# Transformer layer: paged forgetting attention, gated delta rule, product-key experts, embedding gate

A Trainium2 kernel in raw Bass, and a series of changes to it. Each change is traced through the code, then its result is given.

The sync queue streams weight units from DRAM into a four-slot ring `WR` and counts them on `w_loaded[j]`. TensorE turns each unit into a numbered job that writes PSUM bank `n % 4` and raises `pe_job`; ScalarE or VectorE then reads the bank and raises `evac[n % 4]`, which must reach the count of job `n - 4` before the bank is written again. The GPSIMD queue loads convolution and recurrent state, builds mask tiles and stores several outputs. Nearly all on-chip data lives in one SBUF tensor, `arena`, whose regions such as `SC`, `PT`, `PG` and `AB` are reused from phase to phase. Hand-written semaphores are the only order between queues.

## The inputs

The reference program's inputs, by name, type and shape:

~~~text
x_prompt: float32 [1, 256, 2048]
x_sample: float32 [8, 1, 2048]
p_prompt: float32 [1, 1, 256, 256]
p_sample: float32 [1, 8, 1, 256]
cache_fox_k: float32 [1, 80, 128, 8, 128]
cache_fox_v: float32 [1, 80, 128, 8, 128]
cache_fox_logf: float32 [1, 80, 128, 8]
state_gdn: float32 [1, 8, 8, 128, 128]
state_conv: float32 [1, 8, 3, 3072]
page_table: int32 [8, 8]
norm_mix_g: float32 [1, 2048]
w_in: float32 [1, 2048, 11288]
fox_f_bias: float32 [1, 8]
fox_q_norm: float32 [1, 128]
fox_k_norm: float32 [1, 128]
gdn_conv_w: float32 [1, 4, 3072]
gdn_a_log: float32 [1, 8]
gdn_dt_bias: float32 [1, 8]
gdn_norm_g: float32 [1, 128]
w_up_fox: float32 [1, 1024, 2048]
w_up_gdn: float32 [1, 1024, 2048]
w_out: float32 [1, 2048, 2048]
norm_ffn_g: float32 [1, 2048]
peer_w_q: float32 [1, 2048, 2048]
peer_sub_keys: float32 [1, 8, 2, 128, 128]
peer_u: float32 [1, 16384, 2048]
peer_v: float32 [1, 16384, 2048]
norm_ple_g: float32 [1, 2048]
w_ple: float32 [1, 256, 2048]
w_ple_gate: float32 [1, 2048, 2048]
~~~

## The kernel

This version passes the check below. Parts that the changes do not touch are left out, as marked.

~~~python
from contextlib import ExitStack
import numpy as np
import concourse.bass as bass
from concourse import mybir
ALU = mybir.AluOpType
ACT = mybir.ActivationFunctionType
AX = mybir.AxisListType
F32 = mybir.dt.float32
I32 = mybir.dt.int32
U32 = mybir.dt.uint32
P = 128
D_MODEL = 2048
KT = D_MODEL // P
SEQ, NS = 256, 8
T = SEQ + NS
NH = 8
PAGES = 8
POOL = 80
PEER_K = 16
N_KEYS = 128
PLE_KT = 2
EPS = 1e-6
SCALE = 128 ** -0.5
NEG = -1e30
BIGNEG = -3e38
LEVELS = 7
RING = 4
HALF = N_KEYS // 2
PGW = NH * P + NH
EG = 4
W_PHASES = [("A", 56), ("gates", 32), ("up", 16), ("out", 16), ("wq", 16), ("u", 128), ("ple", 16)]
JOB_LIST = [("norm0", 1), ("A", 56), ("small", 1), ("fqk", 16), ("gqk", 16), ("cum", 1), ("bc", 1), ("fvt", 4),
# ... lines 33 to 41 left out
JOB = {}
# ... lines 43 to 46 left out
RS_JOB = [JOB["route"] + o for o in (0, 4, 9)]
IDX_JOB = [JOB["route"] + o for o in (8, 13, 14)]
C_ID, C_ONE, C_UPI, C_LOW, C_IOTA, C_INV, C_CAUS, C_ZERO = 0, 128, 256, 384, 512, 640, 1536, 1920
# ... lines 50 to 68 left out
G_MIX, G_FFN, G_PLE, G_FQ, G_FK, G_GN, G_CONV, G_BIAS, G_ALOG, G_END = 0, 16, 32, 48, 49, 50, 51, 147, 171, 179
def build(nc, xT, pT, wd, vd, wsmall, wple, subk, kx, vx, state, convst, params, consts, ptab,
          o_x, o_k, o_v, o_lf, o_sp, o_ss, o_cs):
    with ExitStack() as ctx:
        NF = 53100
        arena = ctx.enter_context(nc.sbuf_tensor("arena", [P, NF], F32))
        ptb = ctx.enter_context(nc.sbuf_tensor("ptb", [1, NS * PAGES], I32))
        ps = ctx.enter_context(nc.psum_tensor("ps", [P, 8, 512], F32))
        top = [0]
        def take(n):
            a = top[0]
            top[0] += n
            assert top[0] <= NF, top[0]
            return a
        def at(a, n, p=P):
            return arena[0:p, a:a + n]
        CST = take(C_END)
        PAR = take(G_END)
        XT = take(KT * T)
        HT = take(KT * T)
        WR = take(RING * D_MODEL)
        small_base = take(820)
        BIG = top[0]
        PT = take(56 * T)
        OT = take(2 * NH * T)
        PG = take(8 * PGW)
        SC = take(6144)
        BIG_END = NF
# ... lines 97 to 108 left out
        def stake(n):
            a = st_top[0]
            st_top[0] += n
            assert st_top[0] <= small_base + 820, st_top[0] - small_base
            return a
        LGB = stake(72)
        EXS = stake(48)
        BEG = stake(16)
        BCS = stake(256)
        QS = stake(64)
        KS = stake(64)
        VS = stake(64)
        NEGM = stake(16)
        SUMS = stake(16)
        DEL = stake(64)
        ALE = stake(8)
        PSF = stake(64)
        lgb = at(LGB, 72).rearrange("p (c k) -> p c k", c=3)
        SMX, SMU, SMY, SMZ, SMZ2, SMP = (SC + 5184 + 72 * i for i in range(6))
        CST_ST = SC + 3100
        CACC, CSAMP, CPROD, CCOPY = SC + 1500, SC + 2012, SC + 2204, SC + 2396
        WH = BIG
        VR = WH + HALF * T
        AB = VR + EG * D_MODEL
        IDX = AB + 2 * EG * T
        OHA = IDX + 3 * T
        OHB = OHA + 2 * 8 * HALF
        assert OHB + 2 * 8 * P <= BIG_END, OHB + 2 * 8 * P
        QT = BIG
        SK = QT + 16 * T
        RS = SK + 16 * P
        RS2 = RS + 2048
        CA = RS2 + 2048
        CA2 = CA + 2048
        SV = CA2 + 2048
        SI = SV + 256
        SIF = SI + 256
        CV = SIF + 256
        CI = CV + 128
        CSA = CI + 128
        CSB = CSA + 128
        CFA = CSB + 128
        CFB = CFA + 128
        RES = CFB + 128
        RSM = RES + 384
        assert RSM + 32 <= VR + EG * D_MODEL, (RSM, VR)
        GPL = BIG
        WPL = BIG + 16 * T
        PTI = WPL + PLE_KT * D_MODEL
        TMP = PTI + PLE_KT * T
        GT = PT
        MT = SC
        TMU = PT + 40 * T
        def sem(name):
            return ctx.enter_context(nc.semaphore(name))
# ... lines 164 to 202 left out
        def wait_done(eng, n):
            eng.wait_ge(pe_job, n + 1)
        def wait_evac(eng, n):
            eng.wait_ge(evac[n % 4], n // 4 + 1)
        def claim(pe, n):
            if n >= 4:
                wait_evac(pe, n - 4)
        def bank(n):
            return ps[:, n % 4, :]
        class Chain:
            def __init__(self, eng, s):
                self.eng, self.s, self.n = eng, s, 0
            def __call__(self, ins):
                self.n += 1
                ins.then_inc(self.s, 1)
                self.eng.wait_ge(self.s, self.n)
        def unit_job(n):
            for name, count in W_PHASES:
                if n < count:
                    if name == "gates":
                        return JOB["gates0"] + n if n < 16 else JOB["gates1"] + n - 16
                    if name == "u":
                        return JOB["u0"] + n if n < 64 else JOB["u1"] + n - 64
                    return JOB[name] + n
                n -= count
# ... lines 228 to 234 left out
        def _(sp):
# ... lines 236 to 240 left out
            def load_w(n, j):
                sp.dma_start(wr(j), wd[n]).then_inc(w_loaded[j], 16)
            def dyn_w(n, j):
                sp.dma_start(wr(j), wd[bass.ds(n, 1)].rearrange("o p c -> (o p) c")).then_inc(w_loaded[j], 16)
            def peel(n0):
                for j in range(RING):
                    if n0 + j >= RING:
                        sp.wait_ge(pe_job, unit_job(n0 + j - RING) + 1)
                    load_w(n0 + j, j)
            def loop(n0, its):
                peel(n0)
                with sp.Fori(1, its) as it:
                    for j in range(RING):
                        sp.wait_ge(pe_job, it * 4 + (unit_job(n0) - 3 + j))
                        dyn_w(it * 4 + (n0 + j), j)
            loop(W0["A"], 14)
            sp.wait_ge(pt_in, 16)
            def load_page(src, s, j):
                r = sp.value_load(ptb[0:1, bass.ds(s * PAGES + j, 1)], min_val=0, max_val=POOL - 1)
                dst = page(j) if src is kx else page(j)[:, 0:NH * P]
                sp.dma_start(dst, src[bass.ds(r, 1)].rearrange("o p c -> (o p) c")).then_inc(pg_loaded[j], 16)
            for part, src in ((0, kx), (1, vx)):
                g0 = W0["gates"] + 16 * part
                for half in range(2):
                    for j in (2 * half, 2 * half + 1):
                        sp.wait_ge(pe_job, unit_job(g0 + j - RING) + 1)
                        load_w(g0 + j, j)
                    for j in range(PAGES):
                        if part == 0 and half == 0:
                            if j == 0:
                                sp.wait_ge(state_saved, 16 * NS)
                        else:
                            sp.wait_ge(page_done, 64 * part + 8 * half + j - 7)
                        load_page(src, half, j)
                with sp.Fori(1, 4) as it:
                    for half in range(2):
                        for j in (2 * half, 2 * half + 1):
                            sp.wait_ge(pe_job, it * 4 + (unit_job(g0) - 3 + j))
                            dyn_w(it * 4 + (g0 + j), j)
                        for j in range(PAGES):
                            sp.wait_ge(page_done, it * 16 + (64 * part + 8 * half + j - 7))
                            load_page(src, it * 2 + half, j)
            loop(W0["up"], 4)
            loop(W0["out"], 4)
            sp.wait_ge(mt_ready, 1)
            sp.dma_start(at(SK, 16 * P), subk).then_inc(sk_in, 16)
            loop(W0["wq"], 4)
            def v_load(g, j):
                sp.dma_start(at(VR + j * D_MODEL, D_MODEL), g).then_inc(v_loaded[j], 16)
            for half in range(2):
                u0 = W0["u"] + 64 * half
                peel(u0)
                for j in range(EG):
                    if half == 0:
                        wait_evac(sp, IDX_JOB[2])
                    else:
                        sp.wait_ge(y_done, 16 * 16)
                    v_load(vd[64 * half + j], j)
                with sp.Fori(1, 16) as it:
                    for j in range(RING):
                        sp.wait_ge(pe_job, it * 4 + (unit_job(u0) - 3 + j))
                        dyn_w(it * 4 + (u0 + j), j)
                    sp.wait_ge(y_done, it * 16 + 256 * half)
                    for j in range(EG):
                        v_load(vd[bass.ds(it * 4 + (64 * half + j), 1)].rearrange("o p c -> (o p) c"), j)
            loop(W0["ple"], 4)
            for q in range(4):
                sp.wait_ge(fin_ready, 4 * q + 4)
                sp.dma_start(o_x[:, 4 * q * T:(4 * q + 4) * T], at(XT + 4 * q * T, 4 * T)).then_inc(out_dma, 16)
            sp.wait_ge(out_dma, 16 * 4)
            sp.wait_ge(lf_saved, 16)
            sp.wait_ge(cs_saved, 16)
            sp.wait_ge(kv_saved, 32)
            sp.wait_ge(sp_saved, 16)
            sp.wait_ge(state_saved, 16 * NS)
        @block.tensor
        def _(pe):
            mm = nc.tensor.matmul
            def norm(r):
                n = JOB[f"norm{r}"]
                claim(pe, n)
                if r == 0:
                    pe.wait_ge(c_in, 16)
                pe.wait_ge(sq_ready, r + 1)
                for k in range(KT):
                    last = mm(bank(n)[:, 0:T], ones, blk(SC, k), start=(k == 0), stop=(k == KT - 1))
                last.then_inc(pe_job, 1)
            def dense_unit(it, jb, u0, j, src3, kts=range(KT), out_bank=None):
                n = jb + j
                pe.wait_ge(w_loaded[j], it * 16 + 16 * ((u0 + j) // 4 + 1))
                if n >= 4 or not isinstance(it, int):
                    pe.wait_ge(evac[n % 4], it + n // 4)
                for k in range(KT):
                    last = mm(bank(n)[:, 0:T], wr(j)[:, k * P:(k + 1) * P], src3[:, k, :],
                              start=(k == 0), stop=(k == KT - 1))
                last.then_inc(pe_job, 1)
            def dense(name, its, src3, u0=None, jb=None):
                u0 = W0[name] if u0 is None else u0
                jb = JOB[name] if jb is None else jb
                with pe.Fori(0, its) as it:
                    for j in range(RING):
                        dense_unit(it, jb, u0, j, src3)
            norm(0)
            pe.wait_ge(ht_ready, 1)
            dense("A", 14, ht3)
            n = JOB["small"]
            claim(pe, n)
            pe.wait_ge(ws_in, 16)
            for c, m in ((0, P), (1, P), (2, NS)):
                for k in range(KT):
                    last = mm(bank(n)[0:m, c * 24:c * 24 + 24], ht3[:, k, c * P:c * P + m],
                              at(SC + 4224 + k * 24, 24), start=(k == 0), stop=(k == KT - 1))
            last.then_inc(pe_job, 1)
            def block_norm(name, count, c0):
                for b in range(count):
                    n = JOB[name] + b
                    claim(pe, n)
                    pe.wait_ge(bsq_ready, c0 + b + 1)
                    mm(bank(n)[:, 0:T], ones, at(SC + (b % 2) * T, T), start=True, stop=True).then_inc(pe_job, 1)
            block_norm("fqk", 16, 0)
            block_norm("gqk", 16, 16)
            n = JOB["cum"]
            claim(pe, n)
            pe.wait_ge(gates_ready, 1)
            g2 = lgb[:, 0:2, 8:16]
            for q, lhs in enumerate((upi, low, ones)):
                last = mm(bank(n)[:, 16 * q:16 * q + 16].rearrange("p (c h) -> p c h", c=2), lhs, g2, start=True, stop=True)
# ... lines 368 to 381 left out
            wait_evac(pe, JOB["fvt"] + 3)
            pe.wait_ge(bn_ready, 32)
            for h in range(NH):
                n = JOB["fs"] + h
# ... lines 386 to 389 left out
                b = bank(n)
                mm(b[:, 0:P], q[:, 0:P], k[:, 0:P], start=True, stop=False)
                mm(b[:, 0:P], upi, lfl(0), start=False, stop=True)
                mm(b[:, P:2 * P], q[:, P:2 * P], k[:, 0:P], start=True, stop=False)
                mm(b[:, P:2 * P], ones, lfl(0), start=False, stop=False)
                mm(b[:, P:2 * P], upi, lfl(2), start=False, stop=True)
                mm(b[:, 2 * P:3 * P], q[:, P:2 * P], k[:, P:2 * P], start=True, stop=False)
                mm(b[:, 2 * P:3 * P], upi, lfl(1), start=False, stop=True).then_inc(pe_job, 1)
            for h in range(NH):
                n = JOB["fpt"] + h
# ... lines 400 to 405 left out
            for g in range(4):
# ... lines 407 to 409 left out
                for i in range(2):
# ... lines 411 to 413 left out
                    mm(b[:, 0:P], vn(h, 0), pt_(0), start=True, stop=True)
                    mm(b[:, P:2 * P], vn(h, 0), pt_(1), start=True, stop=False)
                    last = mm(b[:, P:2 * P], vn(h, 1), pt_(2), start=False, stop=True)
                last.then_inc(pe_job, 1)
            B1, B2, B3 = SC, SC + 2048, SC + 4096
            B4, B5, B6 = PT, PT + 2048, PT + 4096
            pair = lambda base, h, c: at(base + (2 * h + c) * P, P)
            wait_evac(pe, JOB["fo"] + 3)
# ... lines 422 to 521 left out
            for g in range(4):
# ... lines 523 to 526 left out
                for i in range(2):
                    h = 2 * g + i
                    b = bank(n)[:, i * 256:i * 256 + 256]
                    mm(b[:, 0:P], pair(B6, h, 0), pair(B5, h, 0), start=True, stop=True)
                    mm(b[:, P:2 * P], at(B1 + 1024 + h * P, P), pt3[:, 24 + h, P:2 * P], start=True, stop=False)
                    last = mm(b[:, P:2 * P], pair(B6, h, 1), pair(B5, h, 1), start=False, stop=True)
                last.then_inc(pe_job, 1)
            for g in range(2):
                n = JOB["gs2"] + g
                claim(pe, n)
                for i in range(4):
                    h = 4 * g + i
                    last = mm(bank(n)[:, i * P:(i + 1) * P], pair(B3, h, 1), pair(B6, h, 1), start=True, stop=True)
                last.then_inc(pe_job, 1)
            n = JOB["sg1"]
            claim(pe, n)
            for s in range(NS):
                pe.wait_ge(st_loaded[s], 16)
                for h in range(NH):
                    c = (s * NH + h) * 2
                    last = mm(bank(n)[:, c:c + 2], page(s)[:, h * P:(h + 1) * P],
                              pt3[:, 24 + h:33 + h:8, SEQ + s], start=True, stop=True)
            last.then_inc(pe_job, 1)
            for name, srcs in (("sgk", None), ("sgd", DEL)):
                for g in range(2):
                    n = JOB[name] + g
                    claim(pe, n)
                    if srcs is not None:
                        pe.wait_ge(del_ready, 1)
                    for i in range(4):
                        h = 4 * g + i
                        src = pt3[:, 32 + h, SEQ:T] if srcs is None else at(DEL + h * NS, NS)
                        last = nc.tensor.transpose(bank(n)[0:NS, i * P:(i + 1) * P], src, ident)
# ... lines 560 to 572 left out
            def k_pages(s):
                for j in range(PAGES):
                    pe.wait_ge(pg_loaded[j], s * 16 + 16)
                    for h in range(NH):
                        mm(score[:, bass.ds(s * 64 + (j * 8 + h), 1)], page(j)[:, h * P:(h + 1) * P],
                           arena[:, bass.ds(s + (QS + h * NS), 1)], start=False, stop=False, skip_group_check=True)
                    lf = page(j)[:, NH * P:PGW]
                    last = mm(score[:, bass.ds(s * 64 + j * 8, 8)], low, lf, start=False, stop=False, skip_group_check=True)
                    if j:
                        last = mm(score[:, bass.ds(s * 64, 8 * j)].rearrange("p (a b) -> p a b", b=8), ones,
                                  lf.unsqueeze(1).broadcast_to([P, j, 8]), start=False, stop=False, skip_group_check=True)
                    last.then_inc(page_done, 1)
            def v_pages(s):
                for j in range(PAGES):
                    pe.wait_ge(pg_loaded[j], s * 16 + 144)
                    for h in range(NH):
                        last = mm(attn[:, bass.ds(s + h * NS, 1)], page(j)[:, h * P:(h + 1) * P],
                                  arena[:, bass.ds(s * 64 + (SC + j * 8 + h), 1)], start=False, stop=False, skip_group_check=True)
                    last.then_inc(page_done, 1)
            with pe.Fori(0, 4) as it:
                for half in range(2):
                    for j in (2 * half, 2 * half + 1):
                        dense_unit(it, JOB["gates0"], W0["gates"], j, ht3)
                    k_pages(it * 2 + half)
            n = JOB["smt"]
# ... lines 598 to 607 left out
            mm(bank(n)[:, 0:64], ones, at(SC + 1200, 64), start=True, stop=True).then_inc(pe_job, 1)
            with pe.Fori(0, 4) as it:
                for half in range(2):
                    for j in (2 * half, 2 * half + 1):
                        dense_unit(it, JOB["gates1"], W0["gates"] + 16, j, ht3)
                    v_pages(it * 2 + half)
            pe.wait_ge(of_ready, 1)
            with pe.Fori(0, 4) as it:
                for j in range(RING):
                    n = JOB["up"] + j
                    pe.wait_ge(w_loaded[j], it * 16 + 16 * ((W0["up"] + j) // 4 + 1))
                    pe.wait_ge(evac[n % 4], it + n // 4)
                    for half in range(2):
# ... lines 621 to 632 left out
            def key_scores(c):
                m = P if c < 2 else NS
                for g in range(4):
                    n = RS_JOB[c] + g
                    claim(pe, n)
                    for i in range(4):
                        hp = 4 * g + i
                        last = mm(bank(n)[0:m, i * P:(i + 1) * P], at(QT + hp * T + c * P, m), at(SK + hp * P, P),
                                  start=True, stop=True)
                    last.then_inc(pe_job, 1)
            def turn_results(c):
                m = P if c < 2 else NS
                n = IDX_JOB[c]
                claim(pe, n)
                pe.wait_ge(res_ready, c + 1)
                for i in range(3):
                    last = nc.tensor.transpose(bank(n)[:, i * P:i * P + m], at(RES + i * P, P, m), cst(C_ID, m, m))
                last.then_inc(pe_job, 1)
# ... lines 651 to 656 left out
            for half in range(2):
                wb, ub, g0 = JOB[f"wb{half}"], JOB[f"u{half}"], 16 * half
                def weights_of(it, j):
                    n = wb + j
                    pe.wait_ge(oha_ready, it * 4 + (33 * half + j + 1))
                    pe.wait_ge(ohb_ready, it * 4 + (33 * half + j + 1))
                    pe.wait_ge(evac[n % 4], it + n // 4)
                    for t in range(8):
                        last = mm(bank(n)[:, t * HALF:(t + 1) * HALF], at(OHB + (j % 2) * 8 * P + t * P, P),
                                  at(OHA + (j % 2) * 8 * HALF + t * HALF, HALF), start=True, stop=True)
                    last.then_inc(pe_job, 1)
# ... lines 668 to 671 left out
                def scores(it):
                    for j in range(RING):
                        dense_unit(it, ub, W0["u"] + 64 * half, j, ht3)
                def outputs(it, buf):
                    for d in range(KT):
                        pe.wait_ge(y_added, it * 16 + (256 * half + d + 1))
                        for j in range(EG):
                            if d == 0:
                                pe.wait_ge(v_loaded[j], it * 16 + 16 * (g0 + 1))
                                pe.wait_ge(a_blk, it * 4 + (4 * g0 + j + 1))
                            last = mm(ps[:, 4 + d % 4, 0:T], at(VR + j * D_MODEL + d * P, P),
                                      at(AB + (buf * EG + j) * T, T), start=(j == 0), stop=(j == EG - 1))
                        last.then_inc(y_done, 1)
# ... lines 685 to 704 left out
        def _(act):
            A = nc.scalar.activation
            self_ = Chain(act, ach)
            def norm(r):
                if r == 0:
                    act.wait_ge(x_in, 16)
                else:
                    act.wait_ge((x1_ready, x2_ready)[r - 1], 1)
                A(at(SC, KT * T), at(XT, KT * T), ACT.Square).then_inc(sq_ready, 1)
                n = JOB[f"norm{r}"]
                wait_done(act, n)
                if r == 0:
                    act.wait_ge(c_in, 16)
                A(at(SC + 4608, T), bank(n)[:, 0:T], ACT.Sqrt, bias=eps, scale=1.0 / D_MODEL).then_inc(evac[n % 4], 1)
            def each_block(name, its, func, base, jb=None, b0=0):
                jb = JOB[name] if jb is None else jb
                with act.Fori(0, its) as it:
                    for j in range(RING):
                        n = jb + j
                        act.wait_ge(pe_job, it * 4 + (n + 1))
                        A(arena[:, bass.ds(it * (4 * T) + (base + (b0 + j) * T), T)], bank(n)[:, 0:T],
                          func).then_inc(evac[n % 4], 1)
# ... lines 727 to 732 left out
            def block_norm(name, count, c0, src, scale_bias):
                def square(b):
                    if b >= 2:
                        wait_done(act, JOB[name] + b - 2)
                    A(at(SC + (b % 2) * T, T), src(b), ACT.Square).then_inc(bsq_ready, 1)
                for b in range(2):
                    square(b)
                for b in range(count):
                    n = JOB[name] + b
                    wait_done(act, n)
                    if c0 + b >= 2:
                        act.wait_ge(bn_ready, c0 + b - 1)
                    sc, bi = scale_bias(b)
                    A(at(SC + (2 + b % 2) * T, T), bank(n)[:, 0:T], ACT.Sqrt, bias=bi, scale=sc).then_inc(evac[n % 4], 1)
                    if b + 2 < count:
                        square(b + 2)
            wait_done(act, JOB["small"])
            block_norm("fqk", 16, 0, lambda b: blk(PT, b), lambda b: (1.0, eps128) if b < 8 else (1.0 / P, eps))
            for b in range(24):
                act.wait_ge(conv_acc, b + 1)
                if b == 0:
                    act.wait_ge(conv_copied, 1)
                A(pt3[:, 24 + b, 0:SEQ], at(CACC + (b % 2) * SEQ, SEQ), ACT.Silu).then_inc(conv_out, 1)
            act.wait_ge(convs_ready, 1)
            A(pt3[:, 24:48, SEQ:T], at(CSAMP, 192).rearrange("p (b s) -> p b s", s=NS), ACT.Silu).then_inc(conv_out, 1)
            A(at(PT + 48 * T, 8 * T), at(PT + 48 * T, 8 * T), ACT.Silu).then_inc(conv_out, 1)
            act.wait_ge(conv_out, 26)
            block_norm("gqk", 16, 16, lambda b: blk(PT, 24 + b), lambda b: (float(P), eps128) if b < 8 else (1.0, eps))
# ... lines 761 to 775 left out
            for g in range(4):
                n = JOB["fo"] + g
                wait_done(act, n)
                A(ot3[:, 2 * g:2 * g + 2, 0:SEQ], bank(n).rearrange("p (h t) -> p h t", h=2), ACT.Copy).then_inc(evac[n % 4], 1)
            act.wait_ge(kv_saved, 32)
            act.wait_ge(qs_copied, 3)
            B1, B2, B3 = SC, SC + 2048, SC + 4096
            B4, B5, B6 = PT, PT + 2048, PT + 4096
            for h in range(NH):
                n = JOB["gdk"] + 2 * h
# ... lines 786 to 793 left out
            for name, dst in (("gu", B6), ("gw", B1), ("gs1", B1 + 1024)):
                for g in range(4 if name == "gu" else 2):
                    n = JOB[name] + g
                    wait_done(act, n)
                    if name == "gw" and g == 0:
                        wait_done(act, JOB["gu"] + 3)
                    A(at(dst + g * 512, 512), bank(n), ACT.Copy).then_inc(evac[n % 4], 1)
# ... lines 801 to 814 left out
            for s in range(NS):
                act.dma_start(o_ss[s], page(s)[:, 0:NH * P]).then_inc(state_saved, 16)
            act.wait_ge(og_ready, 1)
            act.wait_ge(sp_saved, 16)
# ... lines 819 to 826 left out
            for c in range(3):
                m = P if c < 2 else NS
                for g in range(4):
                    n = RS_JOB[c] + g
                    wait_done(act, n)
                    if c and g == 0:
                        act.wait_ge(res_ready, c)
                    A(at(RS + 512 * g, 512, m), bank(n)[0:m, :], ACT.Copy).then_inc(evac[n % 4], 1)
# ... lines 835 to 837 left out
            for half in range(2):
                wb, ub, g0 = JOB[f"wb{half}"], JOB[f"u{half}"], 16 * half
                if half:
                    act.wait_ge(a_blk, 64)
                else:
                    wait_evac(act, IDX_JOB[2])
                def weights_of(it, j):
                    n = wb + j
                    act.wait_ge(pe_job, it * 4 + (n + 1))
                    A(wh3[:, bass.ds(it * 32 + 8 * j, 8), :], bank(n).rearrange("p (t a) -> p t a", t=8),
                      ACT.Copy).then_inc(evac[n % 4], 1)
                with act.Fori(0, 8) as it:
                    for j in range(4):
                        weights_of(it, j)
                weights_of(8, 0)
                def gelu(it, buf, first=False):
                    for j in range(RING):
                        n = ub + j
                        act.wait_ge(pe_job, it * 4 + (n + 1))
                        if j == 0 and not first:
                            act.wait_ge(y_done, it * 16 + (256 * half - 16))
                        A(at(AB + (buf * EG + j) * T, T), bank(n)[:, 0:T], ACT.Gelu).then_inc(evac[n % 4], 1)
                gelu(0, 0, first=(half == 0))
                gelu(1, 1)
                with act.Fori(1, 8) as i2:
                    for b in range(2):
                        gelu(i2 * 2 + b, b)
            norm(2)
            each_block("ple", 4, ACT.Sigmoid, GPL)
        @block.gpsimd
        def _(pool):
            pc = Chain(pool, pch)
            wait_done(pool, JOB["norm0"])
            pool.dma_start(at(CST_ST, 576), convst).then_inc(cs_in, 16)
            for s in range(NS):
                pool.dma_start(page(s)[:, 0:NH * P], state[s]).then_inc(st_loaded[s], 16)
            pool.wait_ge(bn_ready, 16)
            pool.dma_start(o_k, at(PT + 8 * T, 8 * T)).then_inc(kv_saved, 16)
            pool.dma_start(o_v, at(PT + 16 * T, 8 * T)).then_inc(kv_saved, 16)
            pool.wait_ge(gates_ready, 1)
            pool.dma_start(o_lf, lgb[:, :, 0:8]).then_inc(lf_saved, 16)
            pool.wait_ge(conv_copied, 1)
            pool.dma_start(o_cs, at(CCOPY, 24 * 27)).then_inc(cs_saved, 16)
            pool.wait_ge(gates_ready, 1)
            wait_evac(pool, JOB["A"] + 55)
            for h in range(NH):
                if h >= 2:
                    wait_done(pool, JOB["fs"] + h - 2)
                for i, (c, m) in enumerate(((0, low), (1, low), (1, ones))):
                    nc.gpsimd.tensor_scalar(at(OT + (h % 2) * 384 + i * P, P), m, lgb[:, c, h:h + 1], 1.0,
                                            ALU.mult, ALU.mult).then_inc(lfl_ready, 1)
            pool.wait_ge(kv_saved, 32)
            pool.wait_ge(qs_copied, 3)
            wait_done(pool, JOB["fo"] + 3)
            for h in range(NH):
                if h >= 2:
                    wait_done(pool, JOB["gdk"] + 2 * h - 4)
                for c in range(2):
                    nc.gpsimd.tensor_scalar(at(OT + 8 * T + (h % 2) * 256 + c * P, P), low, lgb[:, c, 8 + h:9 + h], 1.0,
                                            ALU.mult, ALU.mult).then_inc(lfl_ready, 1)
            B2, B3, B4 = SC + 2048, SC + 4096, PT
            for base in (B3, B4):
                nc.gpsimd.tensor_copy(at(base, 2048).rearrange("p (a b) -> p a b", b=P),
                                      ident.unsqueeze(1).broadcast_to([P, 16, P])).then_inc(t_init, 1)
            wait_done(pool, JOB["gw"] + 1)
            for h in range(NH):
                nc.gpsimd.tensor_scalar(at(B2 + h * P, P), ones, lgb[:, 1, 8 + h:9 + h], 1.0,
                                        ALU.mult, ALU.mult).then_inc(gb_ready, 1)
            pool.wait_ge(s2_ready, 8)
            pool.dma_start(o_sp, at(SC + 1024, 1024)).then_inc(sp_saved, 16)
            pool.wait_ge(y_done, 512)
            pool.dma_start(at(WPL, PLE_KT * D_MODEL), wple).then_inc(ple_in, 16)
            pool.dma_start(at(PTI, PLE_KT * T), pT).then_inc(ple_in, 16)
        @block.vector
        def _(dve):
            V = nc.vector
            ch = Chain(dve, dch)
            def norm(r, gain):
                n = JOB[f"norm{r}"]
                wait_evac(dve, n)
                rt = at(SC + 4608, T)
                ch(V.reciprocal(rt, rt))
                if r == 0:
                    dve.wait_ge(p_in, 16)
                for k in range(KT):
                    last = V.scalar_tensor_tensor(out=ht3[:, k, :], in0=xt3[:, k, :], scalar=par(gain + k), in1=rt,
                                                  op0=ALU.mult, op1=ALU.mult)
                last.then_inc(ht_ready, 1)
            for b in range(4):
                dve.sem_inc(y_added, 1)
            norm(0, G_MIX)
            smx = at(SMX, 72).rearrange("p (c k) -> p c k", c=3)
# ... lines 930 to 955 left out
            y3 = y.rearrange("p (c k) -> p c k", c=3)
            V.tensor_scalar(lgb[:, :, 0:8], pl3[:, :, 0:8], -1.0, None, ALU.mult).then_inc(dch, 1)
            ch.n += 1
            ch(V.scalar_tensor_tensor(out=lgb[:, :, 8:16], in0=pl3[:, :, 8:16], scalar=-1.0,
                                      in1=at(ALE, 8).unsqueeze(1).broadcast_to([P, 3, 8]), op0=ALU.mult, op1=ALU.mult))
            ch(V.tensor_scalar(y3[:, :, 16:24], y3[:, :, 16:24], 1.0, None, ALU.add))
            V.reciprocal(lgb[:, :, 16:24], y3[:, :, 16:24]).then_inc(gates_ready, 1)
            def block_norm(name, count, c0, src, factor, extra=None):
                for b in range(count):
                    n = JOB[name] + b
                    wait_evac(dve, n)
                    rt = at(SC + (2 + b % 2) * T, T)
                    ch(V.reciprocal(rt, rt))
                    x = src(b)
                    ins = V.scalar_tensor_tensor(out=x, in0=x, scalar=factor(b), in1=rt, op0=ALU.mult, op1=ALU.mult)
                    if extra is None:
                        ins.then_inc(bn_ready, 1)
                    else:
                        ch(ins)
                        V.tensor_tensor(x, x, extra(b), ALU.mult).then_inc(bn_ready, 1)
            block_norm("fqk", 16, 0, lambda b: blk(PT, b), lambda b: par(G_FQ if b < 8 else G_FK))
            dve.wait_ge(bn_ready, 16)
            for dst, b0 in ((QS, 0), (KS, 8), (VS, 16)):
                V.tensor_copy(at(dst, 64).rearrange("p (h s) -> p h s", s=NS), pt3[:, b0:b0 + 8, SEQ:T]).then_inc(qs_copied, 1)
            dve.wait_ge(cs_in, 16)
            st4 = at(CST_ST, 576).rearrange("p (b s j) -> p b s j", s=NS, j=3)
            cp3 = at(CCOPY, 24 * 27).rearrange("p (b c) -> p b c", c=27)
            cps = cp3[:, :, 3:27].rearrange("p b (s j) -> p b s j", j=3)
            wj = lambda j: par(G_CONV + 24 * j, 24).unsqueeze(2).broadcast_to([P, 24, NS])
            c24 = lambda a: at(a, 192).rearrange("p (b s) -> p b s", s=NS)
            V.tensor_copy(cp3[:, :, 0:3], pt3[:, 24:48, SEQ - 3:SEQ])
            V.tensor_copy(cps[:, :, :, 0:2], st4[:, :, :, 1:3])
            V.tensor_copy(cps[:, :, :, 2], pt3[:, 24:48, SEQ:T]).then_inc(conv_copied, 1)
            ch(V.tensor_tensor(c24(CSAMP), pt3[:, 24:48, SEQ:T], wj(3), ALU.mult))
            for j in range(3):
                ch(V.tensor_tensor(c24(CPROD), st4[:, :, :, j], wj(j), ALU.mult))
                ch(V.tensor_tensor(c24(CSAMP), c24(CSAMP), c24(CPROD), ALU.add))
            dve.sem_inc(convs_ready, 1)
            for b in range(24):
                if b >= 2:
                    dve.wait_ge(conv_out, b - 1)
                a0 = CACC + (b % 2) * SEQ
                x = pt3[:, 24 + b, :]
                w = lambda j: par(G_CONV + 24 * j + b)
                ch(V.tensor_scalar(at(a0, SEQ), x[:, 0:SEQ], w(3), None, ALU.mult))
                for j in (2, 1, 0):
                    d = 3 - j
                    ins = V.scalar_tensor_tensor(out=at(a0 + d, SEQ - d), in0=x[:, 0:SEQ - d], scalar=w(j),
                                                 in1=at(a0 + d, SEQ - d), op0=ALU.mult, op1=ALU.add)
                    if j:
                        ch(ins)
                    else:
                        ins.then_inc(conv_acc, 1)
            block_norm("gqk", 16, 16, lambda b: blk(PT, 24 + b), lambda b: 1.0)
            dve.wait_ge(bn_ready, 32)
            wait_evac(dve, JOB["cum"])
            ch(V.tensor_tensor(at(BEG, 16).rearrange("p (c h) -> p c h", c=2), lgb[:, 0:2, 16:24],
                               at(EXS, 16).rearrange("p (c h) -> p c h", c=2), ALU.mult))
            eyeb = cst(C_ID, NS, NS).unsqueeze(2).broadcast_to([NS, NS, NH])
            x3 = lambda a: at(a, 64, NS).rearrange("p (s h) -> p s h", h=NH)
            V.tensor_tensor(x3(SC + 1200), lgb[0:NS, 2, 8:16].unsqueeze(1).broadcast_to([NS, NS, NH]), eyeb, ALU.mult)
            V.tensor_tensor(x3(SC + 1264), lgb[0:NS, 2, 16:24].unsqueeze(1).broadcast_to([NS, NS, NH]), eyeb, ALU.mult)
            sh = lambda a: at(a, 64).rearrange("p (s h) -> p h s", h=NH)
            hs = lambda a: at(a, 64).rearrange("p (h s) -> p h s", s=NS)
            dve.wait_ge(qs_copied, 3)
            V.tensor_tensor(sh(SC + 1328), hs(QS), hs(KS), ALU.mult)
            V.tensor_tensor(sh(SC + 1392), pt3[:, 24:32, SEQ:T], pt3[:, 32:40, SEQ:T], ALU.mult).then_inc(bcx_ready, 1)
            n = JOB["bc"]
            wait_done(dve, n)
            V.tensor_copy(at(BCS, 256), bank(n)[:, 0:256]).then_inc(evac[n % 4], 1)
            for q in range(4):
                n = JOB["fvt"] + q
                wait_done(dve, n)
                V.tensor_copy(ot3[:, 8 + 2 * q:10 + 2 * q, 0:SEQ], bank(n).rearrange("p (h t) -> p h t", h=2)).then_inc(evac[n % 4], 1)
            dve.wait_ge(cs_saved, 16)
            for h in range(NH):
                n = JOB["fs"] + h
# ... lines 1033 to 1044 left out
            B1, B2, B3 = SC, SC + 2048, SC + 4096
            B4, B5, B6 = PT, PT + 2048, PT + 4096
            dve.wait_ge(kv_saved, 32)
            for h in range(NH):
                nd, nk = JOB["gdk"] + 2 * h, JOB["gdk"] + 2 * h + 1
# ... lines 1050 to 1056 left out
                for c in range(2):
                    ins = V.scalar_tensor_tensor(out=at(B1 + (2 * h + c) * P, P), in0=bank(nk)[:, c * P:(c + 1) * P],
                                                 scalar=lgb[:, c, 16 + h:17 + h], in1=at(d0 + c * P, P),
                                                 op0=ALU.mult, op1=ALU.mult)
                ins.then_inc(a_ready, 1)
# ... lines 1062 to 1208 left out
            def add_to_x(jb, done):
                with dve.Fori(0, 4) as it:
                    for j in range(RING):
                        n = jb + j
                        dve.wait_ge(pe_job, it * 4 + (n + 1))
                        x = arena[:, bass.ds(it * (4 * T) + (XT + j * T), T)]
                        V.tensor_tensor(x, x, bank(n)[:, 0:T], ALU.add).then_inc(evac[n % 4], 1)
                wait_evac(dve, jb + 15)
                dve.sem_inc(done, 1)
# ... lines 1218 to 1221 left out
                def v(a, n):
                    return at(a, n, m)
                for g in range(4):
                    wait_evac(dve, RS_JOB[c] + g)
                def top16(src, src2, vals, idxs, count, width):
                    for q in range(count):
                        ch(V.max(out=v(vals + 16 * q, 8), in_=v(src + width * q, width)))
                        V.max_index(v(idxs + 16 * q, 8).bitcast(U32), v(vals + 16 * q, 8), v(src + width * q, width))
                        ch(V.match_replace(v(src2 + width * q, width), v(vals + 16 * q, 8), v(src + width * q, width), BIGNEG))
                        ch(V.max(out=v(vals + 16 * q + 8, 8), in_=v(src2 + width * q, width)))
                        ch(V.max_index(v(idxs + 16 * q + 8, 8).bitcast(U32), v(vals + 16 * q + 8, 8), v(src2 + width * q, width)))
# ... lines 1233 to 1268 left out
            for half in range(2):
# ... lines 1270 to 1291 left out
                for b in range(4):
                    wait_evac(dve, wb + 29 + b)
                def weigh(it, buf):
                    for j in range(RING):
                        n = ub + j
                        dve.wait_ge(evac[n % 4], it + (n // 4 + 1))
                        a = at(AB + (buf * EG + j) * T, T)
                        V.tensor_tensor(a, a, arena[:, bass.ds(it * (4 * T) + (WH + j * T), T)], ALU.mult).then_inc(a_blk, 1)
                def add_outputs(it):
                    for d in range(KT):
                        dve.wait_ge(y_done, it * 16 + (256 * half + d + 1))
                        V.tensor_tensor(xt3[:, d, :], xt3[:, d, :], ps[:, 4 + d % 4, 0:T], ALU.add).then_inc(y_added, 1)
# ... lines 1304 to 1321 left out
def kernel(**inputs):
# ... lines 1323 to 1326 left out
    FW = NH * P
    OFF_F, OFF_G = 3 * FW, 3 * FW + NH
    OFF_A = OFF_G + 3 * FW
    OFF_Z = OFF_A + 2 * NH
    OFF_GATE = OFF_Z + FW
    w_in = x["w_in"][0]
    def blocks(w):
        k, n = w.shape
        return w.reshape(k // P, P, n // P, P).transpose(2, 1, 0, 3).reshape(n // P, P, k)
    def cols(a, tiles):
        return c(a.reshape(T, tiles, P).transpose(2, 1, 0)).reshape(P, tiles * T)
# ... lines 1338 to 1373 left out
    for k, a in arrays.items():
        arrays[k] = a = c(a)
        args.append(nc.dram_tensor("in_" + k, a.shape, mybir.dt.from_np(a.dtype), kind="ExternalInput").ap())
    outs = {"o_x": (P, KT * T), "o_k": (P, NH * T), "o_v": (P, NH * T), "o_lf": (P, 3, NH), "o_sp": (P, FW),
            "o_ss": (NS, P, FW), "o_cs": (P, 24 * 27)}
    for k, s in outs.items():
        args.append(nc.dram_tensor(k, s, F32, kind="ExternalOutput").ap())
# ... lines 1381 to 1396 left out
~~~

## The check

Each version is built for the chip and then run in the instruction-level simulator with its race detector on. The run must end, and the outputs must be finite and agree with the reference within bounds. A version can fail by a data race (a PSUM bank conflict among them), a semaphore race, a deadlock, NaN or inf, wrong values, a read of memory that it has not written, or a refusal by the build. The simulator fills memory that was never written with NaN and refuses most reads of bytes that still belong to an earlier tile.

## Change 1, to the kernel above

~~~diff
--- before.py
+++ after.py
@@ -867,17 +867,9 @@
         @block.gpsimd
         def _(pool):
             pc = Chain(pool, pch)
-            wait_done(pool, JOB["norm0"])
             pool.dma_start(at(CST_ST, 576), convst).then_inc(cs_in, 16)
             for s in range(NS):
-                pool.dma_start(page(s)[:, 0:NH * P], state[s]).then_inc(st_loaded[s], 16)
-            pool.wait_ge(bn_ready, 16)
-            pool.dma_start(o_k, at(PT + 8 * T, 8 * T)).then_inc(kv_saved, 16)
-            pool.dma_start(o_v, at(PT + 16 * T, 8 * T)).then_inc(kv_saved, 16)
-            pool.wait_ge(gates_ready, 1)
-            pool.dma_start(o_lf, lgb[:, :, 0:8]).then_inc(lf_saved, 16)
-            pool.wait_ge(conv_copied, 1)
-            pool.dma_start(o_cs, at(CCOPY, 24 * 27)).then_inc(cs_saved, 16)
+                pool.dma_start(page(s)[:, 0:NH * P], state[s]).then_inc(pg_loaded[s], 16)
             pool.wait_ge(gates_ready, 1)
             wait_evac(pool, JOB["A"] + 55)
             for h in range(NH):
@@ -886,6 +878,14 @@
                 for i, (c, m) in enumerate(((0, low), (1, low), (1, ones))):
                     nc.gpsimd.tensor_scalar(at(OT + (h % 2) * 384 + i * P, P), m, lgb[:, c, h:h + 1], 1.0,
                                             ALU.mult, ALU.mult).then_inc(lfl_ready, 1)
+            pool.wait_ge(bn_ready, 16)
+            pool.dma_start(o_k, at(PT + 8 * T, 8 * T)).then_inc(kv_saved, 16)
+            pool.dma_start(o_v, at(PT + 16 * T, 8 * T)).then_inc(kv_saved, 16)
+            pool.dma_start(o_lf, lgb[:, :, 0:8]).then_inc(out_dma, 16)
+            pool.wait_ge(conv_copied, 1)
+            pool.dma_start(o_cs, at(CCOPY, 24 * 27)).then_inc(out_dma, 16)
+            pool.wait_ge(out_dma, 32)
+            pool.sem_inc(cs_saved, 1)
             pool.wait_ge(kv_saved, 32)
             pool.wait_ge(qs_copied, 3)
             wait_done(pool, JOB["fo"] + 3)
@@ -990,7 +990,6 @@
             for j in range(3):
                 ch(V.tensor_tensor(c24(CPROD), st4[:, :, :, j], wj(j), ALU.mult))
                 ch(V.tensor_tensor(c24(CSAMP), c24(CSAMP), c24(CPROD), ALU.add))
-            dve.sem_inc(convs_ready, 1)
             for b in range(24):
                 if b >= 2:
                     dve.wait_ge(conv_out, b - 1)
@@ -1006,6 +1005,7 @@
                         ch(ins)
                     else:
                         ins.then_inc(conv_acc, 1)
+            dve.sem_inc(conv_acc, 1)
             block_norm("gqk", 16, 16, lambda b: blk(PT, 24 + b), lambda b: 1.0)
             dve.wait_ge(bn_ready, 32)
             wait_evac(dve, JOB["cum"])
~~~

The change drops the GPSIMD queue's `norm0` wait, moves its output stores after the `lfl_ready` loop, and signals state loads, stores and `convs_ready`'s event through `pg_loaded`, `out_dma`, `cs_saved` and `conv_acc`. Two things are to be checked: whether the `convst` load into `CST_ST` stays clear of `norm0`'s use of `SC`, and whether every wait on `st_loaded`, `lf_saved`, `cs_saved` and `convs_ready` reaches its count.

`CST_ST = SC + 3100`, so `pool.dma_start(at(CST_ST, 576), convst)` writes floats 3100 to 3675 of `SC`. ScalarE's `norm` for `r == 0` writes `A(at(SC, KT * T), at(XT, KT * T), ACT.Square)`; with `KT` 16 and `T` 264 that covers floats 0 to 4223, the whole load included. The load now opens its queue behind no wait, and the Square waits only for `x_in`, while the load signals `cs_in`. The squares can wipe out `convst`, or `convst` can land among the squares that TensorE sums through `blk(SC, k)`. These two writes to the same bytes have no order, which is a data race.

At the second place the state loads raise `pg_loaded[s]`, while `sg1` waits for `st_loaded[s]` at 16. `lf_saved` loses its 16, `cs_saved` gets at most 1 against `dve.wait_ge(cs_saved, 16)`, and `convs_ready` loses its increment to `conv_acc`. Those waits starve, but they stand behind the `A` units, which wait for `ht_ready` and so for `norm0`. The overlapping writes come first.

Verdict: it fails with a data race.

Result: the version failed with a data race.

~~~text
RaceCondition: Single-core race (core 0)
WRITE(arena) without proper synchronization with prior op WRITE(arena) that updates cs_in to 16, but this WRITE only waited on cs_in >= 0. The prior op is SDMA packets on SWDGE queue 0 (qPoolDynamic) engines 0,1,2,3,4,5,6,7,8,9,10,11,12,13,14,15 (#0 on engine 0).
Prior Instruction I-8876 :  PL DMACopy out=[dt.float32@arena_set+49989:[[53100, 128], [1, 576]]] in=[dt.float32@in_convst_set:[[576, 128], [1, 576]]] queue=qPoolDynamic mode=Copy oob_is_err=True cce_op=AluOpType.bypass single_packet=False ant_dge_precooked=False  update:S[cs_in]+=16
Current Instruction I-7933 : ACT Activation wait:S[x_in]>=16 out=[dt.float32@arena_set+46889:[[53100, 128], [1, 4224]]] in=[dt.float32@arena_set+2165:[[53100, 128], [1, 4224]], 0, 1, 0] func=ActivationFunctionType.Square  update:S[sq_ready]++1
~~~

## Change 2, to the kernel above

~~~diff
--- before.py
+++ after.py
@@ -850,14 +850,14 @@
                     for j in range(4):
                         weights_of(it, j)
                 weights_of(8, 0)
-                def gelu(it, buf, first=False):
+                def gelu(it, buf):
                     for j in range(RING):
                         n = ub + j
                         act.wait_ge(pe_job, it * 4 + (n + 1))
-                        if j == 0 and not first:
+                        if j == 0 and (half or not isinstance(it, int)):
                             act.wait_ge(y_done, it * 16 + (256 * half - 16))
                         A(at(AB + (buf * EG + j) * T, T), bank(n)[:, 0:T], ACT.Gelu).then_inc(evac[n % 4], 1)
-                gelu(0, 0, first=(half == 0))
+                gelu(0, 0)
                 gelu(1, 1)
                 with act.Fori(1, 8) as i2:
                     for b in range(2):
~~~

The change removes the `first` argument of `gelu` and makes its `y_done` wait depend on `half` and on whether `it` is a Python integer. Two things are to be checked: whether `gelu(1, 1)` in the first half needs no `y_done` wait before writing its `AB` buffer, and whether `i2 * 2 + b` inside the `Fori` is not an `int`, so that the wait is kept there.

With `half` 0 the starting code's wait in `gelu(1, 1)` is for 1 * 16 + (0 - 16) = 0, a count that `y_done` holds from the start, so its removal frees nothing. Buffer 1 of `AB` has no earlier reader in `outputs`. `assert RSM + 32 <= VR + EG * D_MODEL` keeps the routing scratch below `AB`. `AB` does overlay part of `PG`, but `v_pages` precedes the `u` units on TensorE, whose matmuls complete in program order (the Trainium skill, "TensorE: Matmul & The Clock Gate"), and `gelu` first waits for `pe_job`. With `half` 1 the condition is true, and the two peeled calls keep their waits for 240 and 256.

`act.Fori` gives a run-time index: it feeds `bass.ds`, and `dense_unit` uses the same `isinstance` test to recognise it. `i2 * 2 + b` is an expression on that index, so the wait is emitted. `it` runs from 2 to 15, and the threshold equals 16 * (`it` - 1) + 256 * `half`, the end of `outputs` for `it` - 2, the previous reader of that buffer.

Verdict: it passes the check.

Result: the version passed the check.

## Change 3, to the kernel above

~~~diff
--- before.py
+++ after.py
@@ -870,14 +870,7 @@
             wait_done(pool, JOB["norm0"])
             pool.dma_start(at(CST_ST, 576), convst).then_inc(cs_in, 16)
             for s in range(NS):
-                pool.dma_start(page(s)[:, 0:NH * P], state[s]).then_inc(st_loaded[s], 16)
-            pool.wait_ge(bn_ready, 16)
-            pool.dma_start(o_k, at(PT + 8 * T, 8 * T)).then_inc(kv_saved, 16)
-            pool.dma_start(o_v, at(PT + 16 * T, 8 * T)).then_inc(kv_saved, 16)
-            pool.wait_ge(gates_ready, 1)
-            pool.dma_start(o_lf, lgb[:, :, 0:8]).then_inc(lf_saved, 16)
-            pool.wait_ge(conv_copied, 1)
-            pool.dma_start(o_cs, at(CCOPY, 24 * 27)).then_inc(cs_saved, 16)
+                pool.dma_start(page(s)[:, 0:NH * P], state[s]).then_inc(pg_loaded[s], 16)
             pool.wait_ge(gates_ready, 1)
             wait_evac(pool, JOB["A"] + 55)
             for h in range(NH):
@@ -886,6 +879,14 @@
                 for i, (c, m) in enumerate(((0, low), (1, low), (1, ones))):
                     nc.gpsimd.tensor_scalar(at(OT + (h % 2) * 384 + i * P, P), m, lgb[:, c, h:h + 1], 1.0,
                                             ALU.mult, ALU.mult).then_inc(lfl_ready, 1)
+            pool.wait_ge(bn_ready, 16)
+            pool.dma_start(o_k, at(PT + 8 * T, 8 * T)).then_inc(kv_saved, 16)
+            pool.dma_start(o_v, at(PT + 16 * T, 8 * T)).then_inc(kv_saved, 16)
+            pool.dma_start(o_lf, lgb[:, :, 0:8]).then_inc(out_dma, 16)
+            pool.wait_ge(conv_copied, 1)
+            pool.dma_start(o_cs, at(CCOPY, 24 * 27)).then_inc(out_dma, 16)
+            pool.wait_ge(out_dma, 32)
+            pool.sem_inc(cs_saved, 1)
             pool.wait_ge(kv_saved, 32)
             pool.wait_ge(qs_copied, 3)
             wait_done(pool, JOB["fo"] + 3)
@@ -990,7 +991,6 @@
             for j in range(3):
                 ch(V.tensor_tensor(c24(CPROD), st4[:, :, :, j], wj(j), ALU.mult))
                 ch(V.tensor_tensor(c24(CSAMP), c24(CSAMP), c24(CPROD), ALU.add))
-            dve.sem_inc(convs_ready, 1)
             for b in range(24):
                 if b >= 2:
                     dve.wait_ge(conv_out, b - 1)
@@ -1006,6 +1006,7 @@
                         ch(ins)
                     else:
                         ins.then_inc(conv_acc, 1)
+            dve.sem_inc(conv_acc, 1)
             block_norm("gqk", 16, 16, lambda b: blk(PT, 24 + b), lambda b: 1.0)
             dve.wait_ge(bn_ready, 32)
             wait_evac(dve, JOB["cum"])
~~~

The change moves the GPSIMD queue's output stores after the `lfl_ready` loop and signals state loads, stores and `convs_ready`'s event through `pg_loaded`, `out_dma`, `cs_saved` and `conv_acc`. Two things are to be checked: whether the waits on `st_loaded`, `lf_saved`, `cs_saved` and `convs_ready` all reach their counts, and whether the `lfl_ready` loop can finish without anything that waits for the moved stores.

The state loads now raise `pg_loaded[s]`, while `sg1` waits for `st_loaded[s]` at 16. `lf_saved` loses its 16, `cs_saved` gets at most 1 against waits for 16, and `convs_ready` loses its only printed increment. The `lfl_ready` loop waits for `fs` jobs from `h` = 2, and VectorE enters its own `fs` loop only behind `dve.wait_ge(cs_saved, 16)`. These waits starve, but all stand behind the convolution loop: ScalarE reaches `act.wait_ge(convs_ready, 1)` only after its 24 waits on `conv_acc`.

In that loop the last `scalar_tensor_tensor` of each `b` raises `conv_acc` without passing through `ch`. For `b` = 23 ScalarE waits for 24. The new `dve.sem_inc(conv_acc, 1)` follows that instruction with no wait between them. The Trainium skill, "PSUM — Partial Sum Buffer", says the sequencer runs semaphore operations once earlier instructions are dispatched, not complete. The count stands at 23 after `b` = 22, so either increment can make it 24. If the `sem_inc` does, Silu reads `CACC + SEQ` while VectorE is still accumulating there. This is a semaphore race.

Verdict: it fails with a semaphore race.

Result: the version failed with a semaphore race.

~~~text
SemaphoreRace: Activation (I-8117) waits for semaphore $152 conv_acc >= 24, which can be met by DVE (I-9322) (incremented it to 24) and also by DVE (I-9323) (incremented it to 25): on hardware the wait may pass after either.
~~~

## Change 4, on top of change 2

~~~diff
--- before.py
+++ after.py
@@ -342,7 +342,11 @@
                         dense_unit(it, jb, u0, j, src3)
             norm(0)
             pe.wait_ge(ht_ready, 1)
-            dense("A", 14, ht3)
+            for j in range(RING):
+                dense_unit(0, JOB["A"], W0["A"], j, ht3)
+            with pe.Fori(1, 14) as it:
+                for j in range(RING):
+                    dense_unit(it, JOB["A"], W0["A"], j, ht3)
             n = JOB["small"]
             claim(pe, n)
             pe.wait_ge(ws_in, 16)
~~~

The change takes the first four `A` units out of the tensor queue's loop, issues them with `it` equal to 0, and starts the remaining `Fori` at 1. Two things are to be checked: whether the peeled units that skip the `evac` wait write banks with no result still to be read, and whether the `w_loaded` and `evac` thresholds and the unit count stay right with the loop running from 1.

`JOB_LIST` begins with `("norm0", 1), ("A", 56)`, so `norm0` is job 0 in bank 0 and the peeled units are jobs 1 to 4. Jobs 1, 2 and 3 are below 4 and `it` is the integer 0, so they skip the `evac` wait; they open banks 1, 2 and 3, which no earlier job used. In the version it starts from, their first-trip threshold was 0 + `n // 4` = 0, so nothing is lost. Job 4 returns to bank 0 and still waits for `evac[0]` at 1, which the Sqrt of `norm0` raises after reading the bank.

The peeled units wait for `w_loaded[j]` at 16, the first load of each slot, and the loop's trip 1 waits for 32, the second. Inside `Fori` the index is not an integer, so all four positions wait for `evac[n % 4]` at `it + n // 4`; that is the count after job `n + 4 * (it - 1)`, the bank's previous user. Trips 1 to 13 give 52 units, and 4 + 52 = 56, so `pe_job` takes the same values in the same order.

Verdict: it passes the check.

Result: the version passed the check.

## Change 5, to the kernel above

~~~diff
--- before.py
+++ after.py
@@ -307,9 +307,7 @@
             for q in range(4):
                 sp.wait_ge(fin_ready, 4 * q + 4)
                 sp.dma_start(o_x[:, 4 * q * T:(4 * q + 4) * T], at(XT + 4 * q * T, 4 * T)).then_inc(out_dma, 16)
-            sp.wait_ge(out_dma, 16 * 4)
-            sp.wait_ge(lf_saved, 16)
-            sp.wait_ge(cs_saved, 16)
+            sp.wait_ge(out_dma, 16 * 6)
             sp.wait_ge(kv_saved, 32)
             sp.wait_ge(sp_saved, 16)
             sp.wait_ge(state_saved, 16 * NS)
@@ -328,7 +326,7 @@
             def dense_unit(it, jb, u0, j, src3, kts=range(KT), out_bank=None):
                 n = jb + j
                 pe.wait_ge(w_loaded[j], it * 16 + 16 * ((u0 + j) // 4 + 1))
-                if n >= 4 or not isinstance(it, int):
+                if n >= 4:
                     pe.wait_ge(evac[n % 4], it + n // 4)
                 for k in range(KT):
                     last = mm(bank(n)[:, 0:T], wr(j)[:, k * P:(k + 1) * P], src3[:, k, :],
@@ -541,7 +539,7 @@
             n = JOB["sg1"]
             claim(pe, n)
             for s in range(NS):
-                pe.wait_ge(st_loaded[s], 16)
+                pe.wait_ge(pg_loaded[s], 16)
                 for h in range(NH):
                     c = (s * NH + h) * 2
                     last = mm(bank(n)[:, c:c + 2], page(s)[:, h * P:(h + 1) * P],
~~~

The change replaces three final sync-queue waits with one on `out_dma`, makes `dense_unit` wait on `evac` only when `n >= 4`, and has `sg1` wait on `pg_loaded`. Two things are to be checked: whether looped `A` units with `n` below 4 cannot overwrite a bank before its evacuation, and whether increments exist that bring `pg_loaded[s]` to 16 at `sg1` and `out_dma` to `16 * 6`.

`JOB_LIST` puts `norm0` at job 0 and the `A` units from job 1, so in `dense("A", 14, ht3)` the Python value `n` is 1, 2, 3 and 4 for the four positions. The loop body is built once, so `if n >= 4` leaves out the `evac` wait for `j` = 0, 1 and 2 on all 14 trips. On trip 1, `j` = 0 is job 5 and writes bank 1, where job 1 left its result. Its `w_loaded[0]` wait for 32 depends on `pe_job`, hence on job 1's matmuls and not on its reader. The wait before it, at `j` = 3 of trip 0, asks for `evac[0]` at 1, which the `norm0` Sqrt alone supplies. Job 1's reader may still be reading bank 1 when TensorE writes it: a data race and a bank collision.

At the second place the state loads still raise `st_loaded[s]`, and the first `load_page` stands behind `state_saved`. `out_dma` gets 4 * 16 = 64 against 96, since the `o_lf` and `o_cs` stores raise `lf_saved` and `cs_saved`. Both waits come long after the second `A` trip.

Verdict: it fails with a data race.

Result: the version failed with a data race.

~~~text
PsumBankConflict: PSUM bank conflict (core 0): PE WRITE(ps) and the earlier Activation READ(ps) both use PSUM bank 1, partitions 0-31, and nothing orders them: the earlier instruction is Activation instruction #3 and engine PE is only synchronized with Activation instructions through #2. Two engines may not access one 2048-byte PSUM bank within the same 32-partition quadrant at the same time, reads included and whether or not their bytes overlap (here partitions 0-127 on Activation and 0-127 on PE): the bank is one single-ported RAM per partition and the hardware does not arbitrate. On trn2 the NEFF runs to completion and NRT reports TRAINIUM_NC_ERROR_TYPE_PSUM_COLLISION (NRT_EXEC_COMPLETED_WITH_ERR, code 1004), a colliding read can return corrupted data and a colliding Activation or DVE write is mostly dropped; measured for every pairing of a PE write, an Activation read or write and a DVE read or write in one block, clean across quadrants and across banks. Order the two with a semaphore wait, or put them on different banks. (neuron-cc's scheduler fences such pairs, in a pass concourse does not run; Tile serializes the accesses to each PSUM bank.)
[cut]
~~~
